# A change to a kernel

A Trainium2 kernel in raw Bass. Each change is traced through the code before it is run; then its result is given, and at the end why.

## The inputs

From the reference program:

~~~python
D_MODEL = 1024
BATCH = 1
SEQ = 512
DEPTH = 1
DEC_BATCH = 8
DEC_SEQ = 1
PAST_LEN = 2048
PAGE_SIZE = 128
HEAD_DIM = 64
HEADS_A = 8
DILATED_CONFIGS = ((128, 1), (512, 4), (2048, 16))
WINDOW_A = 2048
HEADS_B = 8
KV_HEADS_B = 2
GROUP_B = HEADS_B // KV_HEADS_B
WINDOW_B = 128
BLOCK = 128
ROPE_THETA = 10000.0
NORM_EPS = 1e-6
NEG_INF = -1e30
SCALE = HEAD_DIM ** -0.5
WIDTH_A = HEADS_A * HEAD_DIM
WIDTH_B = HEADS_B * HEAD_DIM
KV_WIDTH_B = KV_HEADS_B * HEAD_DIM
IN_WIDTHS = (WIDTH_A, WIDTH_A, WIDTH_A, WIDTH_B, KV_WIDTH_B, KV_WIDTH_B, D_MODEL, D_MODEL)
D_IN = sum(IN_WIDTHS)
SPLIT_POINTS = tuple(int(v) for v in np.cumsum(IN_WIDTHS)[:-1])
N_KEYS = 128
N_EXPERTS = N_KEYS * N_KEYS
PEER_HEADS = 8
PEER_TOPK = 16
PEER_HALF = 128
PEER_QUERY_DIM = 2 * PEER_HALF
PEER_CHUNK = 128
kernel_name = 'hybrid_dilated_swa_peer_step'
_drawn_inputs = setup_inputs
def setup_inputs(seed: int = 0) -> dict:
    key = jax.random.key(seed)
    ks = jax.random.split(key, 20)
    def nrm(k, shape, scale):
        return jax.random.normal(k, shape, jnp.float32) * scale
    win_a = min(WINDOW_A, PAST_LEN)
    win_b = min(WINDOW_B, PAST_LEN)
    return {
        'x_prompt': nrm(ks[0], (BATCH, SEQ, D_MODEL), 1.0),
        'x_sample': nrm(ks[1], (DEC_BATCH, DEC_SEQ, D_MODEL), 1.0),
        'cache_a_k': nrm(ks[2], (DEPTH, DEC_BATCH, win_a, HEADS_A, HEAD_DIM), 1.0),
        'cache_a_v': nrm(ks[3], (DEPTH, DEC_BATCH, win_a, HEADS_A, HEAD_DIM), 1.0),
        'cache_b_k': nrm(ks[4], (DEPTH, DEC_BATCH, win_b, KV_HEADS_B, HEAD_DIM), 1.0),
        'cache_b_v': nrm(ks[5], (DEPTH, DEC_BATCH, win_b, KV_HEADS_B, HEAD_DIM), 1.0),
        'norm_mix': 1.0 + nrm(ks[6], (DEPTH, D_MODEL), 0.1),
        'w_in': nrm(ks[7], (DEPTH, D_MODEL, D_IN), D_MODEL ** -0.5),
        'w_branch_a': nrm(ks[8], (DEPTH, WIDTH_A, D_MODEL), WIDTH_A ** -0.5),
        'w_branch_b': nrm(ks[9], (DEPTH, WIDTH_B, D_MODEL), WIDTH_B ** -0.5),
        'w_out': nrm(ks[10], (DEPTH, D_MODEL, D_MODEL), D_MODEL ** -0.5),
        'sink_b': nrm(ks[11], (DEPTH, HEADS_B), 0.5),
        'norm_ffn': 1.0 + nrm(ks[12], (DEPTH, D_MODEL), 0.1),
        'w_peer_q': nrm(ks[13], (DEPTH, D_MODEL, PEER_HEADS * PEER_QUERY_DIM), D_MODEL ** -0.5),
        'peer_sub_keys': nrm(ks[14], (DEPTH, 2, N_KEYS, PEER_HALF), PEER_HALF ** -0.5),
        'peer_u': nrm(ks[15], (DEPTH, N_EXPERTS, D_MODEL), D_MODEL ** -0.5),
        'peer_v': nrm(ks[16], (DEPTH, N_EXPERTS, D_MODEL), 0.5),
        'norm_final': 1.0 + nrm(ks[17], (D_MODEL,), 0.1),
    }
def setup_inputs(seed=0):
    import zlib
    import numpy as np
    out = dict(_drawn_inputs(seed))
    spreads = {}
    factors = {'sink_b': 7.301}
    for name, (base, spread) in spreads.items():
        noise = np.random.default_rng([zlib.crc32(name.encode()), seed]).standard_normal(out[name].shape)
        drawn = base * np.exp(spread * noise) if base else spread * noise
        out[name] = __import__('jax').numpy.asarray(drawn.astype(out[name].dtype))
    for name, factor in factors.items():
        out[name] = (out[name] * factor).astype(out[name].dtype)
    return out
~~~

## The kernel

This version passes the check below. Parts that the changes do not touch are left out, as marked.

~~~python
import numpy as np
import concourse.bass as bass
from concourse import mybir
from contextlib import ExitStack
P = 128
D = 1024
KO = D // P
SEQ, DEC, PAST = 512, 8, 2048
TILES = SEQ // P
SAMPLE = TILES
ALL = TILES + 1
HD, HA, HB, KVB = 64, 8, 8, 2
NH = HA + HB
WA, WB, WK = HA * HD, HB * HD, KVB * HD
QA, KA, VA, QB, KB, VB = 0, WA, 2 * WA, 3 * WA, 3 * WA + WB, 3 * WA + WB + WK
ZW = 3 * WA + WB + 2 * WK
# ... lines 17 to 20 left out
CHUNK = 512
NK, PH, TOPK = 128, 8, 16
SLOTS = PH * TOPK
# ... lines 24 to 30 left out
QUAD = 4
GATES = 4 * ALL
SLOT0, LAG = 29, 5
G = 2
R = P // G
NHEADS = TILES * PH
UQ = (TILES * SLOTS + DEC) // QUAD
TILE_Q = SLOTS // QUAD
SQ = 124
S0 = SQ * QUAD
RANK = {0: 0, 1: 1, 2: 2, SAMPLE: 3, 3: 4}
def prompt_slot(s):
    return s if s < S0 else s - DEC if s >= S0 + DEC else None
def asked(p):
# ... lines 45 to 50 stand in the diff
LAGS = {"query": 0, "query_out": 0, "score": 1, "score_out": 1, "lists": 3, "sums": 4, "pick": 5, "spread": 6, "weigh": 7, "index": 8}
# ... lines 52 to 58 stand in the diff
    plan = [[] for _ in range(SLOT0 + UQ + LAG + 7)]
    def put(x, *piece):
        plan[x].append(piece)
# ... lines 62 to 96 left out
    for t, (a, b, c, d, e) in {0: (17, 18, 19, 19, 20), 1: (38, 39, 41, 42, 43), 2: (55, 56, 58, 74, 75),
                               SAMPLE: (70, 71, 73, 76, 77), 3: (72, 73, 75, 78, 79)}.items():
        put(a, "branches", t, 0)
        put(b, "branches", t, 1)
        put(c, "merged", t)
# ... lines 102 to 119 stand in the diff
        put(SLOT0 + q + 4, "gelu", n)
        put(SLOT0 + q + 4, "wq", n)
        put(SLOT0 + q + LAG, "turn_w", n)
# ... lines 123 to 127 left out
    for i in range(3):
        put(SLOT0 + SQ + 2 + LAG + 1 + i, "finish", SAMPLE, i)
    return plan
PLAN = layout()
# ... lines 132 to 150 stand in the diff
CHAIN = ("square", "norm", "hidden", "query", "query_out", "score", "score_out", "lists", "sums", "pick")
def beside(x, pieces):
    names = [p[0] for p in pieces]
# ... lines 154 to 156 left out
def other_order(x, pieces, beside):
    if beside == "chain":
        return sorted(pieces, key=lambda p: 0 if p[0] in CHAIN else 1)
    return sorted(pieces, key=lambda p: 3 if beside and p[0] in ATT else 1 if x and p[0] == "gate" else FIRST.get(p[0], 2))
PE_PLAN = [tensor_order(pieces, beside(x, pieces)) for x, pieces in enumerate(PLAN)]
PLAN = [other_order(x, pieces, beside(x, pieces)) for x, pieces in enumerate(PLAN)]
# ... lines 163 to 193 stand in the diff
    f32, u32 = mybir.dt.float32, mybir.dt.uint32
    ALU, ACT, AX = mybir.AluOpType, mybir.ActivationFunctionType, mybir.AxisListType
    q_scratch = nc.dram_tensor("q_scratch", (DEC, WA + WB), f32).ap()
    g_scratch = nc.dram_tensor("g_scratch", (DEC, 2 * D), f32).ap()
    with ExitStack() as ctx:
        def sb(name, shape, dt=f32):
            return ctx.enter_context(nc.sbuf_tensor(name, shape, dt))
        KTW, KBTW = (WA // P) * SEQ, KVB * SEQ
        arena = sb("arena", [P, ALL * ZW + KTW + KBTW])
        GT = sb("GT", [P, ALL, 2 * D])
        WR = sb("WR", [P, 16 * D])
        XS = sb("XS", [P, KO * ALL * P])
        PP = sb("PP", [P, 2 * D])
        GF = sb("GF", [P, 2 * D])
        ident = sb("ident", [P, P])
        skT = sb("skT", [P, 2, NK])
# ... lines 210 to 220 left out
        idG = sb("idG", [P, R])
# ... lines 222 to 235 left out
        Z = arena[:, 0:ALL * ZW].rearrange("p (t n) -> p t n", t=ALL)
# ... lines 237 to 243 left out
        oT_2d = [Z[:, t, 0:D] for t in range(TILES)]
# ... lines 245 to 263 left out
        w_mix = w_ring
        mT = oT + [KD[:, 0:KO * DEC].rearrange("p (k n) -> p k n", k=KO)]
        gate_a = [GT[:, t, 0:D] for t in range(TILES)] + [Z[:, 1, 0:D]]
# ... lines 267 to 276 stand in the diff
        Ssc = XS[:, D + 512:2 * D].rearrange("p (b c n) -> p b c n", b=2, c=2)
        eF = GF[:, 768:768 + SLOTS]
        topv = GF[:, 896:960].rearrange("p (b c k) -> p b c k", b=2, c=2)
# ... lines 280 to 290 stand in the diff
        hss, hstd, hrstd = stats[:, 72:73], stats[:, 73:74], stats[:, 74:75]
        yss, ysum, ystd, yrstd = stats[:, 76:78], stats[:, 78:79], stats[:, 79:80], stats[:, 80:81]
        gsum, grec = stats[:, 82:84], stats[:, 84:86]
        nm_s, den_s, rden_s, es_s = stats[:, 86:88], stats[:, 88:90], stats[:, 92:94], stats[0:64, 94:95]
        epsc = stats[:, 90:91]
        pair = ctx.enter_context(nc.psum_tensor("bank0", [P, 2 * CHUNK], f32))
        bank = [pair[:, 0:CHUNK], pair[:, CHUNK:2 * CHUNK]]
        bank += [ctx.enter_context(nc.psum_tensor(f"bank{i}", [P, CHUNK], f32)) for i in range(2, 8)]
        held = pair[:, :]
        acc = [bank[6:8], bank[2:4]]
        S = {}
        def sem(name):
            S[name] = ctx.enter_context(nc.semaphore(name))
# ... lines 304 to 310 stand in the diff
                  "ystat", "ysum", "ystd", "gexp_in", "gexp", "chosen", "listed", "gated", "y_ready",
                  "id_in", "es_in", "es_out", "es_in_s", "es_out_s", "sg", "swm", "tT", "kd", "eps", "g_out", "ga_in", "gb_in",
                  "eV", "vi", "wS", "sel", "copies_b", "held"):
            sem(n)
        y_out = [sem(f"y_out{t}") for t in range(ALL)]
# ... lines 316 to 322 stand in the diff
        w_in_v = w_in.rearrange("(k p) n -> p k n", p=P)
        w_a_v = w_a.rearrange("(k p) n -> p k n", p=P)
        w_b_v = w_b.rearrange("(k p) n -> p k n", p=P)
        w_o_v = w_o.rearrange("(k p) n -> p k n", p=P)
        w_pq_v = w_pq.rearrange("(k p) n -> p k n", p=P)
# ... lines 328 to 330 left out
        def misc_bank(*item):
            return 4 + MISC[item] % 2
        def filled(eng, *item):
            eng.wait_ge(full[misc_bank(*item)], MISC0 + MISC[item] // 2 + 1)
            return bank[misc_bank(*item)]
        def emptied(eng, *item):
            eng.wait_ge(free[misc_bank(*item)], MISC0 + MISC[item] // 2 + 1)
# ... lines 338 to 344 left out
        def _(sp):
# ... lines 346 to 398 left out
            for t in range(TILES):
                sp.wait_ge(S["rot"], t + 1)
                rows = slice(t * P, (t + 1) * P)
                sp.dma_start(akp[rows, :], Z[:, t, KA:KA + WA]).then_inc(stored[t], 16)
                sp.dma_start(avp[rows, :], Z[:, t, VA:VA + WA]).then_inc(stored[t], 16)
                if t == TILES - 1:
                    sp.dma_start(bkp, Z[:, t, KB:KB + WK]).then_inc(stored[t], 16)
                    sp.dma_start(bvp, Z[:, t, VB:VB + WK]).then_inc(stored[t], 16)
            def branch_weights(batch, c):
# ... lines 408 to 411 left out
                cols = slice(c * CHUNK, (c + 1) * CHUNK)
                sp.dma_start(w_mix[c][:, 0:4, :], w_a_v[:, :, cols]).then_inc(S[f"ab_in{c}"], 16)
                sp.dma_start(w_mix[c][:, 4:8, :], w_b_v[:, :, cols]).then_inc(S[f"ab_in{c}"], 16)
# ... lines 415 to 431 stand in the diff
                present(kv[b % 2], S[f"kv_in{b % 2}"], aks, bks, b)
                sp.dma_start(qbc[b % 2], q_scratch[b, :].partition_broadcast(P)).then_inc(S[f"q_in{b % 2}"], 16)
# ... lines 434 to 438 left out
            def answer(t):
                sp.wait_ge(S["y_ready"], RANK[t] + 1)
                sp.dma_start(y_p[t * P:(t + 1) * P, :], resid[t]).then_inc(y_out[t], 16)
# ... lines 442 to 457 left out
            sp.dma_start(g_scratch, GT[0:DEC, SAMPLE, :]).then_inc(S["g_out"], 16)
            sp.wait_ge(S["sW"], 2)
            sp.dma_start(gffn, g_ffn.partition_broadcast(P)).then_inc(S["gffn_in"], 16)
# ... lines 461 to 515 stand in the diff
            sp.dma_start(y_s, resid[SAMPLE][0:DEC, :]).then_inc(y_out[SAMPLE], 16)
            answer(3)
            for t in range(ALL):
# ... lines 519 to 524 left out
        def _(pool):
            nc.gpsimd.memset(GT[:, SAMPLE, 0:D], 0.0).then_inc(S["x_zero"], 1)
# ... lines 527 to 530 left out
            pool.wait_ge(S["w_in0"], 16)
            for b in range(DEC):
                for src, dst in ((cak, aks), (cav, avs)):
# ... lines 534 to 536 left out
                    nc.gpsimd.dma_start(dst[b, n:PAST - 1, :], src[b, n + 1:PAST, :]).then_inc(S["copies"], 16)
# ... lines 538 to 552 left out
            def fetch_u(s):
                p = prompt_slot(s)
                if s == S0:
                    pool.wait_ge(S["tT"], 1)
# ... lines 557 to 560 left out
                if U_OLD[s] is not None:
                    pool.wait_ge(S["u_used"], U_OLD[s] + 1)
                elif U_AT[s] == 4:
                    pool.wait_ge(S["u_used"], SLOTS)
                elif U_AT[s] == 5:
                    pool.wait_ge(y_out[0], 16)
                elif U_AT[s] == 6:
                    pool.wait_ge(S["held"], 1)
# ... lines 569 to 574 stand in the diff
                if s == 0:
                    filled(pool, "sample_back", 0)
                p = prompt_slot(s)
                if p is not None and p % TOPK == 0:
                    pool.wait_ge(S["vi"], p // TOPK + 1)
                if V_OLD[s] is not None and s % G == 0:
# ... lines 581 to 590 stand in the diff
            for pieces in PLAN:
                for piece in pieces:
                    if piece[0] == "quad":
# ... lines 594 to 601 left out
        def _(act):
# ... lines 603 to 607 left out
            act.wait_ge(S["stat"], ALL)
# ... lines 609 to 623 left out
            def evac(dst, *item, blocks=4, cols=P):
                b = filled(act, *item)
                nc.scalar.activation(dst, b[:, 0:blocks * P].rearrange("p (k n) -> p k n", n=P)[:, :, 0:cols], ACT.Copy)\
                    .then_inc(free[misc_bank(*item)], 1)
# ... lines 628 to 649 left out
            for pieces in PLAN:
                for stage, *at in pieces:
# ... lines 652 to 713 left out
                    elif stage == "sample_turn":
# ... lines 715 to 719 left out
                        last.then_inc(free[misc_bank("sample_turn", 0)], 1)
                    elif stage == "sample_back":
                        act.wait_ge(S["sO"], DEC)
                        nc.scalar.activation(sOb[0:64, :], bank[6][0:64, :], ACT.Copy).then_inc(S["sB"], 1)
                        nc.scalar.activation(sOb[64:P, 3 * P:4 * P], bank[6][64:P, 0:WK], ACT.Copy).then_inc(S["sB"], 1)
# ... lines 725 to 728 left out
                    elif stage == "square":
                        t = at[0]
                        emptied(act, "out", t, 0, 0)
# ... lines 732 to 752 stand in the diff
                        if n >= 2:
                            act.wait_ge(S["listed"], n - 1)
                        evac(Ssc[:, h % 2, :, :], "score", t, h, 0, blocks=2)
# ... lines 756 to 760 left out
                    elif stage == "finish" and at[1] == 0:
                        t = at[0]
                        n, b = (P if t < TILES else DEC), acc[t % 2]
                        act.wait_ge(S["v_used"], (S0 + DEC) // G if t == SAMPLE else (asked(SLOTS * t + SLOTS - 1) + 1) // G)
# ... lines 765 to 773 left out
        def _(pe):
            pe.wait_ge(S["id_in"], 32)
            def transpose_x(m):
                pe.wait_ge(x_in[m], 16)
                for half in range(2):
                    if m:
                        pe.wait_ge(free[half], m)
                    for k in range(4):
                        col = (4 * half + k) * P
# ... lines 783 to 816 left out
            def take(*item):
                i = MISC[item]
                pe.wait_ge(free[4 + i % 2], MISC0 + i // 2)
                return bank[4 + i % 2], full[4 + i % 2]
            def transposes(src, blocks, *item):
                b, landed = take(*item)
                for k in range(blocks):
                    last = nc.tensor.transpose(b[:, k * P:(k + 1) * P], src[:, k * P:(k + 1) * P], ident[:, :])
                last.then_inc(landed, 1)
# ... lines 826 to 843 left out
            def values(t, hd):
# ... lines 845 to 849 left out
                turned, n = turn_at(t, hd)
# ... lines 851 to 871 left out
            def quad(q):
# ... lines 873 to 892 left out
                if t == SAMPLE:
                    pe.wait_ge(S["swm"], 1)
                    for j in range(QUAD):
                        s = QUAD * v + j
                        pe.wait_ge(v_landed[V_AT[s]], 16 * V_FILL[s])
# ... lines 898 to 900 left out
                        if j % G == G - 1:
                            last.then_inc(S["v_used"], 1)
                    return
                pe.wait_ge(S["diag"], p // QUAD + 1)
                for first in range(0, QUAD, G):
                    for j in range(G):
                        s = QUAD * v + first + j
                        pe.wait_ge(v_landed[V_AT[s]], 16 * V_FILL[s])
# ... lines 909 to 915 stand in the diff
            for pieces in PE_PLAN:
                for stage, *at in pieces:
                    if stage == "quad":
                        quad(at[0])
                    elif stage == "gate":
                        c, m = 4 + at[0] // ALL, Z_ORDER[at[0] % ALL]
                        pe.wait_ge(S[f"w_in{c % 2}"], 16 * (c // 2 + 1 + c % 2))
                        b, landed = take("gate", at[0], 0)
# ... lines 924 to 929 left out
                        last.then_inc(landed, 1)
                    elif stage == "gate_sum":
                        c = at[0]
                        emptied(pe, "gate", c * ALL, 0)
                        b, landed = take("gate_sum", c, 0)
                        nc.tensor.matmul(b[0:DEC, :], sel[:, :], GT[:, SAMPLE, c * CHUNK:(c + 1) * CHUNK], start=True, stop=True)\
                            .then_inc(landed, 1)
# ... lines 937 to 965 left out
                    elif stage == "sample_soft":
                        pe.wait_ge(S["qk"], DEC)
                        b, landed = take("sample_soft", 0)
# ... lines 969 to 971 left out
                        b, landed = take("sample_soft", 1)
# ... lines 973 to 977 left out
                    elif stage == "sample_turn":
                        pe.wait_ge(S["sW"], 2)
                        b, landed = take("sample_turn", 0)
# ... lines 981 to 985 left out
                    elif stage == "sample_back":
                        pe.wait_ge(S["sB"], 2)
                        b, landed = take("sample_back", 0)
# ... lines 989 to 992 left out
                    elif stage == "branches":
# ... lines 994 to 1002 left out
                        for br in range(2):
                            b, landed = take("branches", t, c, br)
# ... lines 1005 to 1007 left out
                            last.then_inc(landed, 1)
                    elif stage == "merged":
                        t = at[0]
                        n = P if t < TILES else DEC
                        pe.wait_ge(S["merged"], 2 * MIX_ORDER[t] + 2)
                        for half in range(2):
                            b, landed = take("merged", t, half)
                            for k in range(4):
                                col = (4 * half + k) * P
                                last = nc.tensor.transpose(b[:, k * P:k * P + n], gate_a[t][0:n, col:col + P], ident[0:n, 0:n])
                            last.then_inc(landed, 1)
                    elif stage == "out":
# ... lines 1020 to 1024 left out
                        b, landed = take("out", t, c, 0)
                        for k in range(KO):
                            last = nc.tensor.matmul(b[0:n, :], mT[t][:, k, 0:n], w_mix[c][:, k, :],
                                                    start=(k == 0), stop=(k == KO - 1))
# ... lines 1029 to 1059 stand in the diff
                            b, landed = take("rows", at[0], c)
                            nc.tensor.matmul(b[:, :], ident[0:DEC, at[0]:at[0] + 1].to_broadcast([DEC, P]),
                                             hidden[SAMPLE][0:DEC, c * CHUNK:(c + 1) * CHUNK], start=True, stop=True).then_inc(landed, 1)
                    elif stage == "sample_turn_lists":
                        pe.wait_ge(S["gated"], ALL * PH)
                        for i, src in enumerate((eF, gate_all[:, SAMPLE % 2, :])):
                            b, landed = take("sample_turn_lists", i)
                            nc.tensor.transpose(b[:, 0:P], src, ident[:, :]).then_inc(landed, 1)
        @block.vector
        def _(dve):
# ... lines 1070 to 1077 left out
            for m in range(ALL):
                for half in range(2):
                    dve.wait_ge(full[half], m + 1)
# ... lines 1081 to 1123 left out
            def normalise(t, br):
# ... lines 1125 to 1142 left out
                i, _ = values_at(t, br)
# ... lines 1144 to 1192 left out
            def sample_own():
                b = filled(dve, "sample_back", 0)
                for r in range(2):
                    rows = slice(HD * r, HD * r + HD)
# ... lines 1197 to 1275 left out
            def hold(t):
                for i in range(2):
                    emptied_scores = nth(TILES - 1, NH - 2 + i) + 1
                    dve.wait_ge(free[i], emptied_scores)
                dve.wait_ge(S["u_used"], HELD_FROM[t] * QUAD)
                V_.tensor_copy(held, hidden[t]).then_inc(S["held"], 1)
                dve.wait_ge(S["held"], t)
            def quad(q):
                if q in HELD_FROM.values():
                    hold(q // TILE_Q)
                for j in range(QUAD):
# ... lines 1287 to 1290 left out
                    dve.wait_ge(u_landed[U_AT[s]], 16 * U_FILL[s])
                    p = prompt_slot(s)
                    if p is not None:
                        row = held if q >= HELD_FROM[1] else hidden[q // TILE_Q]
                        V_.scalar_tensor_tensor(u, u, 1.0, row, ALU.mult, ALU.mult,
                                                accum_out=dots[:, p // TOPK % 4, p % TOPK:p % TOPK + 1]).then_inc(S["u_used"], 1)
                    else:
# ... lines 1298 to 1304 stand in the diff
                    dve.wait_ge(S["tT"], 2)
                    dve.wait_ge(S["eps"], 2)
                    V_.tensor_tensor(WM[:, :, :].rearrange("p a b -> p (a b)")[:, 0:64:9], sdots[:, 1, :], gateT[:, :], ALU.mult)\
                        .then_inc(S["swm"], 1)
            def index(t, h):
                n = PH * t + h
                dve.wait_ge(S["eV"], n + 1)
                if t >= 2:
                    dve.wait_ge(S["v_used"], (SLOTS * (t - 2) + TOPK * (h + 1)) // G)
                V_.tensor_copy(eVu[t % 2][:, h * TOPK:(h + 1) * TOPK], eV[:, n % 2, :]).then_inc(S["vi"], 1)
            def weights(n):
# ... lines 1316 to 1318 left out
                V_.tensor_tensor(gelus[:, n % 4, :], gelus[:, n % 4, :], gate_all[:, n // PH % 2, h * TOPK:(h + 1) * TOPK], ALU.mult)\
                    .then_inc(S["w"], 1)
# ... lines 1321 to 1329 stand in the diff
            for pieces in PLAN:
                for stage, *at in pieces:
# ... lines 1332 to 1342 left out
                    elif stage == "turned":
# ... lines 1344 to 1346 left out
                        for c in range(2):
                            V_.tensor_copy(KD.rearrange("p (g c d) -> p g c d", g=KVB, c=2)[:, :, c, :],
                                           Z[:, t, KB:KB + WK].rearrange("p (g d) -> p g d", g=KVB)).then_inc(S["kd"], 1)
# ... lines 1350 to 1380 left out
                        V_.tensor_tensor(ga, ga, gb, ALU.add).then_inc(S["merged"], 1)
                    elif stage == "out":
# ... lines 1383 to 1387 left out
                        V_.tensor_tensor(r, r, b[0:n, :], ALU.add).then_inc(free[misc_bank("out", t, c, 0)], 1)
                    elif stage == "norm":
                        t = at[0]
                        dve.wait_ge(S["hstd"], t + 1)
                        if t == 0:
                            dve.wait_ge(S["gffn_in"], 16)
                        mark(V_.reciprocal(hrstd, hstd))
                        settle()
                        V_.scalar_tensor_tensor(hidden[t], resid[t], hrstd, gffn, ALU.mult, ALU.mult).then_inc(S["hn"], 1)
# ... lines 1397 to 1403 left out
                        weigh(*at)
                    elif stage == "sample_turn_lists":
# ... lines 1406 to 1411 stand in the diff
                        dve.wait_ge(S["ystat"], 2 * RANK[t] + 2)
                        V_.tensor_tensor(ysum[0:n, :], yss[0:n, 0:1], yss[0:n, 1:2], ALU.add).then_inc(S["ysum"], 1)
                    elif stage == "finish" and at[1] == 2:
# ... lines 1415 to 1417 left out
                        if t == 0:
                            dve.wait_ge(S["gfin_in"], 16)
# ... lines 1420 to 1458 left out
def kernel(**inputs):
# ... lines 1460 to 1465 left out
    for name, a in named:
        arrays[f"in_{name}_dram"] = a
        args.append(nc.dram_tensor(f"in_{name}_dram", a.shape, _mybir.dt.from_np(a.dtype), kind="ExternalInput").ap())
    for i, shape in enumerate(_OUTS):
        args.append(nc.dram_tensor(f"out_{i}_dram", shape, _mybir.dt.float32, kind="ExternalOutput").ap())
# ... lines 1471 to 1479 left out
~~~

## The check

Each version is built for the chip and then run in the instruction-level simulator with its race detector on. The run must end, and the outputs must be finite and agree with the reference within bounds. A version can fail by a data race, a semaphore race, a deadlock, NaN or inf, wrong values, a read of memory that it has not written, or a refusal by the build. The simulator fills memory that was never written with NaN and refuses most reads of bytes that still belong to an earlier tile.

## Change 1, to the kernel above

~~~diff
--- before.py
+++ after.py
@@ -45,6 +45,24 @@
     return p if p < S0 else p + DEC
 def asked_q(p):
     return asked(p * QUAD) // QUAD
+JOINT = 2
+COLS = 2 * P + DEC
+LATER = {3: slice(0, P), SAMPLE: slice(P, P + DEC)}
+def block_of(t, h):
+    return (h + (0, PH - 1, PH - 3)[t]) % PH
+def query_buffer(t, h):
+    return 1 if (t, h) == (1, PH - 2) or t == JOINT and h % 2 == 0 else 0
+QUERIES = [(t, h) for t in range(JOINT + 1) for h in range(PH)]
+def query_loads():
+    loads, held, count, user = {}, [None, None], [0, 0], [None, None]
+    for t, h in QUERIES:
+        b = query_buffer(t, h)
+        new = held[b] != block_of(t, h)
+        count[b] += new
+        loads[t, h] = (b, count[b], user[b] if new else None, new)
+        held[b], user[b] = block_of(t, h), (t, h)
+    return loads
+QUERY_LOADS = query_loads()
 HELD_FROM = {t: max(t * TILE_Q, 38) for t in range(1, TILES)}
 LAGS_FIRST = {"query": 0, "query_out": 0, "score": 1, "score_out": 1, "lists": 2, "sums": 3, "pick": 4, "spread": 5, "weigh": 5,
               "index": 6}
@@ -52,7 +70,7 @@
 def head_at(t, h):
     if t == 0:
         return (24, 27, 31, 34, 38, 41, 44, 46)[h]
-    return SLOT0 + {1: 20, 2: 51, 3: 75, SAMPLE: 99}[t] + {1: 4, SAMPLE: 2}.get(t, 3) * h
+    return SLOT0 + {1: 20, 2: 55, 3: 76, SAMPLE: 99}[t] + {1: 4, SAMPLE: 2}.get(t, 3) * h
 def slot_of(i):
     return i if i < 18 else 17 + (i - 17) // 2 if i < 23 else i - 3
 def layout():
@@ -102,18 +120,19 @@
         put(d, "out", t, 0)
         put(e, "out", t, 1)
     for t in range(ALL):
-        x = head_at(t, 0)
-        put(x - 4 if t > 1 else x - 3, "square", t)
-        put(x - 2, "norm", t)
-        put(x - 1, "hidden", t)
+        x = head_at(min(t, JOINT), 0)
+        a, b, c = {0: (3, 2, 1), 1: (3, 2, 1), 2: (8, 7, 6), 3: (4, 3, 2), SAMPLE: (3, 2, 1)}[t]
+        put(x - a, "square", t)
+        put(x - b, "norm", t)
+        put(x - c, "hidden", t)
         for h in range(PH):
             x = head_at(t, h)
             for stage, lag in (LAGS if t else LAGS_FIRST).items():
-                if t == SAMPLE and stage in ("spread", "index"):
+                if t == SAMPLE and stage in ("spread", "index") or t > JOINT and stage in ("query", "query_out"):
                     continue
                 put(x + lag - ((t, h) == (0, 0) and lag >= 2), stage, t, h)
     for b in range(DEC):
-        put(head_at(SAMPLE, PH - 1) + 1 + b, "rows", b)
+        put(head_at(SAMPLE, PH - 1) + 1 + b if b < DEC // 2 else SLOT0 + SQ, "rows", b)
     put(head_at(SAMPLE, PH - 1) + 8, "sample_turn_lists")
     for n in range(NHEADS):
         q = asked_q(4 * n)
@@ -132,19 +151,21 @@
 BIG = ("gate", "branches", "out", "query")
 USES = {"gate": 1, "gate_sum": 1, "turned": 4, "post": 2, "sample_soft": 2, "sample_turn": 1, "sample_back": 1, "branches": 2, "merged": 2, "out": 1,
         "hidden": 2, "query": 1, "score": 1, "rows": 2, "sample_turn_lists": 2}
+def uses_of(piece):
+    return 2 if piece[0] == "query" and piece[1] == JOINT else USES.get(piece[0], 0)
 def tensor_order(pieces, beside):
     head, rest, uses = [], [], 0
     for p in pieces:
-        if p[0] in BIG and uses + USES[p[0]] <= 2 and not any(r[0] in ("turned", "post", "merged", "hidden") for r in pieces):
+        if p[0] in BIG and uses + uses_of(p) <= 2 and not any(r[0] in ("turned", "post", "merged", "hidden") for r in pieces):
             head.append(p)
-            uses += USES[p[0]]
+            uses += uses_of(p)
         else:
             rest.append(p)
     if beside == "chain":
         return sorted(pieces, key=lambda p: 0 if p[0] in CHAIN else 1)
     if beside:
         two = sum(p[0] == "att" for p in rest) == 2
-        rest.sort(key=lambda p: 2 if p[0] == "quad" else 1 if two and p[0] == "att" else 0)
+        rest.sort(key=lambda p: 3 if p[0] == "rows" and p[1] >= DEC // 2 else 2 if p[0] == "quad" else 1 if two and p[0] == "att" else 0)
     return head + rest
 FIRST = {"quad": 0, "gelu": 1, "turn_w": 1, "wq": 2.5, "diag": 1, "index": 1, "square": 1}
 ATT = ("first", "att", "end")
@@ -163,31 +184,28 @@
 MISC = {}
 for _pieces in PE_PLAN:
     for _piece in _pieces:
-        for _j in range(USES.get(_piece[0], 0)):
+        for _j in range(uses_of(_piece)):
             MISC[_piece + (_j,)] = len(MISC)
 MISC0 = 5
 BATCHES = ((0,), (1,), (2, SAMPLE, 3))
 BATCH = {t: i for i, ts in enumerate(BATCHES) for t in ts}
 MIX_ORDER = {t: i for i, t in enumerate((0, 1, 2, SAMPLE, 3))}
-def ring(slots, buffers):
-    where, filled, before, last = [], [], [], {}
+def ring(slots, sizes):
+    order, where, filled, before, last = [], [], [], [], {}
     for s in range(slots):
-        b = buffers(s)
+        if s in sizes:
+            order = list(range(len(order), sizes[s])) + order
+        b = order.pop(0)
+        order.append(b)
         where.append(b)
         before.append(last.get(b))
         filled.append(where.count(b))
         last[b] = s
     return where, filled, before
-UR, VR = 8, 12
-WIDER_U, WIDER_V, WIDEST_V = 44 * QUAD, 56 * QUAD, 80 * QUAD
-def u_buffer(s):
-    return s % 4 if s < WIDER_U else s % 8
-def v_buffer(s):
-    if s < WIDER_V:
-        return s % 8
-    return (s - WIDER_V) % 10 if s < WIDEST_V else (s - WIDEST_V + 10) % 12
-U_AT, U_FILL, U_OLD = ring(TILES * SLOTS + DEC, u_buffer)
-V_AT, V_FILL, V_OLD = ring(TILES * SLOTS + DEC, v_buffer)
+UR, VR = 12, 16
+U_AT, U_FILL, U_OLD = ring(TILES * SLOTS + DEC, {0: 4, 44 * QUAD: 8, 80 * QUAD: UR})
+V_AT, V_FILL, V_OLD = ring(TILES * SLOTS + DEC, {0: 8, 56 * QUAD: 12, 78 * QUAD: VR})
+D_AT, _, D_OLD = ring(TILES * TILE_Q, {0: 4, 60: 6})
 def hybrid_step_kernel(nc, x_p, x_s, cak, cav, cbk, cbv, g_mix, w_in, w_a, w_b, w_o, sink, g_ffn, w_pq, subk,
                        pu, pv, g_fin, masks_d, rope_d, sbias_d, ident_d, iota_d,
                        y_p, y_s, akp, avp, bkp, bvp, aks, avs, bks, bvs):
@@ -267,10 +285,10 @@
         gate_b = [GT[:, t, D:2 * D] for t in range(TILES)] + [Z[:, 2, D:2 * D]]
         hidden, resid = gate_a, gate_b
         w_q0 = GT[:, SAMPLE, :].rearrange("p (k n) -> p k n", k=KO)
-        wide = [WR[:, j * 2 * D:(j + 1) * 2 * D] for j in range(4)] + [arena[:, ALL * ZW:ALL * ZW + 2 * D], PP[:, :]]
-        w_q = [w_q0] + [a.rearrange("p (k n) -> p k n", k=KO) for a in wide]
-        w_q7 = [a.rearrange("p (k n) -> p k n", k=4) for a in (arena[:, ALL * ZW + 2 * D:ALL * ZW + 3 * D],
-                                                               arena[:, SAMPLE * ZW:SAMPLE * ZW + D])]
+        w_q = [w_q0, PP[:, :].rearrange("p (k n) -> p k n", k=KO)]
+        hn_joint = arena[:, ALL * ZW:ALL * ZW + KO * COLS].rearrange("p (k n) -> p k n", k=KO)
+        LQ = COLS - P
+        q_later = WR[:, 0:PH * 2 * LQ].rearrange("p (h c n) -> p h c n", h=PH, c=2)
         gfin, gffn = Z[:, 3, D:2 * D], GF[:, D:2 * D]
         hnT = XS[:, 0:D].rearrange("p (k n) -> p k n", k=KO)
         qpT = XS[:, D:D + 512].rearrange("p (b c n) -> p b c n", b=2, c=2)
@@ -280,11 +298,16 @@
         topi = GF[:, 960:1024].bitcast(u32).rearrange("p (b c k) -> p b c k", b=2, c=2)
         U = [XS[:, (2 + j) * D:(3 + j) * D] for j in range(3)] + [Z[:, 0, 0:D]]
         U += [hidden[0], resid[0], hidden[1], O]
+        U += [PP[:, 0:D], PP[:, D:2 * D]] + [arena[:, ALL * ZW + j * D:ALL * ZW + (j + 1) * D] for j in range(2)]
         V = [WR[:, (8 + j) * D:(9 + j) * D] for j in range(8)]
-        V += [oT_2d[2], oT_2d[3], hidden[2], resid[1]]
-        diag = [Z[:, j // 2, QB + j % 2 * 4 * R:QB + (j % 2 + 1) * 4 * R].rearrange("p (s c) -> p s c", s=4) for j in range(4)]
+        V += [oT_2d[2], oT_2d[3], WR[:, PH * 2 * LQ:PH * 2 * LQ + D], arena[:, SAMPLE * ZW:SAMPLE * ZW + D]]
+        V += [hidden[2], resid[1], GT[:, SAMPLE, 0:D], GT[:, SAMPLE, D:2 * D]]
+        blocks = [Z[:, j // 2, QB + j % 2 * 4 * R:QB + (j % 2 + 1) * 4 * R] for j in range(4)]
+        blocks += [Z[:, t, 2 * D:2 * D + 4 * R] for t in (2, 3)]
+        diag = [a.rearrange("p (s c) -> p s c", s=4) for a in blocks]
         eVu = [Z[:, t, 2 * D:2 * D + SLOTS].bitcast(u32) for t in range(2)]
-        hbc = [WR[:, j * D:(j + 1) * D] for j in range(DEC)]
+        HBC = DEC // 2
+        hbc = [WR[:, (HBC + j) * D:(HBC + j + 1) * D] for j in range(HBC)]
         yjunk = [Z[:, c, VA:VA + CHUNK] for c in range(2)]
         ss, std, rstd = stats[:, 0:5], stats[:, 5:10], stats[:, 10:15]
         nm, den, rden, es = stats[:, 16:32], stats[:, 32:48], stats[:, 48:64], stats[:, 64:72]
@@ -304,7 +327,7 @@
             return S[name]
         full = [sem(f"full{i}") for i in range(8)]
         free = [sem(f"free{i}") for i in range(8)]
-        for n in ("const_in", "w_in0", "w_in1", "ab_in0", "ab_in1", "out_in0", "out_in1", "wq0_in", "gffn_in", "gfin_in",
+        for n in ("const_in", "w_in0", "w_in1", "ab_in0", "ab_in1", "out_in0", "out_in1", "gffn_in", "gfin_in",
                   "x_zero", "copies", "stat", "std", "rstd", "rot", "rot_s", "probs", "pv", "onorm", "merged",
                   "dve", "kvzero", "q_out", "kv_in0", "kv_in1", "q_in0", "q_in1", "v_in0", "v_in1", "v_in2",
                   "qk", "sP", "sE", "sW", "sO", "sB", "sT", "sZ", "hn", "hstat", "hstd", "u_used", "v_used", "gelu", "w", "diag",
@@ -316,7 +339,7 @@
         stored = [sem(f"stored{t}") for t in range(TILES)]
         x_in = [sem(f"x_in{t}") for t in range(ALL)]
         u_landed = [sem(f"u_landed{j}") for j in range(UR)]
-        wq_in = [sem(f"wq_in{h}") for h in range(PH)]
+        wq_in = [sem(f"wq_in{b}") for b in range(2)]
         x_again_in = [sem(f"x_again{t}") for t in range(ALL)]
         v_landed = [sem(f"v_landed{j}") for j in range(VR)]
         block = ctx.enter_context(nc.Block())
@@ -415,17 +438,18 @@
             def out_weights(batch, c):
                 filled(sp, "branches", BATCHES[batch][-1], c, 1)
                 sp.dma_start(w_mix[c], w_o_v[:, :, c * CHUNK:(c + 1) * CHUNK]).then_inc(S[f"out_in{c}"], 16)
-            def query_weights(n):
-                if n:
-                    filled(sp, "query", (n - 1) // PH, (n - 1) % PH, 0)
-                h = n % PH
-                sp.dma_start(w_q0, w_pq_v[:, :, 2 * h * P:(2 * h + 2) * P]).then_inc(S["wq0_in"], 16)
+            def query_weights(t, h):
+                b, _, user, new = QUERY_LOADS[t, h]
+                if not new:
+                    return
+                if user is not None:
+                    filled(sp, "query", *user, 1 if user[0] == JOINT else 0)
+                n = block_of(t, h)
+                sp.dma_start(w_q[b], w_pq_v[:, :, 2 * n * P:(2 * n + 2) * P]).then_inc(wq_in[b], 16)
             def x_again(t):
                 sp.wait_ge(S["merged"], 2 * MIX_ORDER[t] + 2)
                 n = P if t < TILES else DEC
                 sp.dma_start(gate_b[t][0:n, :], x_p[t * P:(t + 1) * P, :] if t < TILES else x_s).then_inc(x_again_in[t], 16)
-            def kept_weights(h):
-                sp.dma_start(w_q[h], w_pq_v[:, :, 2 * h * P:(2 * h + 2) * P]).then_inc(wq_in[h], 16)
             def keys(b):
                 sp.wait_ge(S["qk"], b - 1)
                 past(kv[b % 2], S[f"kv_in{b % 2}"], cak, cbk, b)
@@ -461,55 +485,45 @@
             out_weights(0, 0)
             out_weights(0, 1)
             sp.wait_ge(S["g_out"], 16)
-            query_weights(0)
+            query_weights(0, 0)
             x_again(0)
             branch_weights(1, 0)
             branch_weights(1, 1)
             values(3)
             values(4)
-            query_weights(1)
+            query_weights(0, 1)
             values(5)
             values(6)
-            query_weights(2)
+            query_weights(0, 2)
             values(7)
-            for n in range(3, 6):
-                query_weights(n)
+            for h in range(3, 6):
+                query_weights(0, h)
             out_weights(1, 0)
             out_weights(1, 1)
             x_again(1)
-            query_weights(6)
-            query_weights(7)
+            query_weights(0, 6)
+            query_weights(0, 7)
             branch_weights(2, 0)
             branch_weights(2, 1)
             sp.dma_start(gate_a[SAMPLE][0:DEC, :], g_scratch[:, 0:D]).then_inc(S["ga_in"], 16)
-            query_weights(PH)
-            query_weights(PH + 1)
-            query_weights(PH + 2)
+            for h in range(4):
+                query_weights(1, h)
             x_again(2)
-            query_weights(PH + 3)
-            query_weights(PH + 4)
-            sp.wait_ge(S["onorm"], 2 * TILES - 1)
-            kept_weights(5)
-            filled(sp, "query", 1, 4, 0)
-            kept_weights(0)
+            query_weights(1, 4)
+            query_weights(1, 5)
             sp.wait_ge(S["onorm"], 2 * TILES)
-            kept_weights(6)
-            for half in range(2):
-                sp.dma_start(w_q7[half], w_pq_v[:, 4 * half:4 * half + 4, 14 * P:16 * P]).then_inc(wq_in[7], 16)
+            query_weights(1, 6)
             sp.dma_start(gate_b[SAMPLE][0:DEC, :], g_scratch[:, D:2 * D]).then_inc(S["gb_in"], 16)
             sp.wait_ge(stored[3], 64)
             sp.dma_start(gfin, g_fin.partition_broadcast(P)).then_inc(S["gfin_in"], 16)
+            query_weights(1, 7)
             answer(0)
             x_again(SAMPLE)
             out_weights(2, 0)
             out_weights(2, 1)
             x_again(3)
-            filled(sp, "out", 3, 0, 0)
-            kept_weights(1)
-            kept_weights(2)
-            filled(sp, "out", 3, 1, 0)
-            kept_weights(3)
-            kept_weights(4)
+            for h in range(PH):
+                query_weights(JOINT, h)
             answer(1)
             answer(2)
             sp.wait_ge(S["y_ready"], RANK[SAMPLE] + 1)
@@ -569,6 +583,8 @@
                 elif U_AT[s] == 7:
                     emptied(pool, "post", TILES - 1, 0)
                     emptied(pool, "post", TILES - 1, 1)
+                elif U_AT[s] >= 8:
+                    filled(pool, "query", JOINT, PH - 1, 1)
                 pool.nop(nofuse=True)
                 gather(U[U_AT[s]], pu, expert(s), u_landed[U_AT[s]])
             def fetch_v(s):
@@ -581,10 +597,12 @@
                     pool.wait_ge(S["v_used"], V_OLD[s] // G + 1)
                 elif V_OLD[s] is None and V_AT[s] in (8, 9):
                     filled(pool, "out", (2, 3)[V_AT[s] - 8], 1, 0)
-                elif V_AT[s] == 10 and V_OLD[s] is None:
+                elif V_AT[s] == 12 and V_OLD[s] is None:
                     pool.wait_ge(S["held"], 2)
-                elif V_AT[s] == 11 and V_OLD[s] is None:
+                elif V_AT[s] == 13 and V_OLD[s] is None:
                     pool.wait_ge(y_out[1], 16)
+                elif V_AT[s] >= 14 and V_OLD[s] is None:
+                    filled(pool, "query", JOINT, PH - 1, 1)
                 if s % G == 0:
                     pool.nop(nofuse=True)
                 gather(V[V_AT[s]], pv, expert_v(s), v_landed[V_AT[s]])
@@ -732,21 +750,35 @@
                         emptied(act, "out", t, 1, 0)
                         if t == 1:
                             filled(act, "query", 0, PH - 1, 0)
+                        if t > JOINT:
+                            act.wait_ge(S["hn"], t)
                         nc.scalar.activation(hidden[t] if t >= 2 else XS[:, 0:D], resid[t], ACT.Square, accum_out=hss).then_inc(S["hstat"], 1)
                         act.wait_ge(S["hstat"], t + 1)
                         nc.scalar.activation(hstd, hss, ACT.Sqrt, bias=epsc, scale=1.0 / D).then_inc(S["hstd"], 1)
                     elif stage == "hidden":
-                        evac(hnT[:, 0:4, :], "hidden", at[0], 0)
-                        evac(hnT[:, 4:8, :], "hidden", at[0], 1)
+                        t = at[0]
+                        n = P if t < TILES else DEC
+                        col = {2: 0, 3: P, SAMPLE: 2 * P}.get(t)
+                        dst = hnT if t < JOINT else hn_joint[:, :, col:col + n]
+                        evac(dst[:, 0:4, :], "hidden", t, 0, cols=n)
+                        evac(dst[:, 4:8, :], "hidden", t, 1, cols=n)
                     elif stage == "rows":
-                        filled(act, "query", SAMPLE, PH - 1, 0)
+                        if at[0] >= HBC:
+                            act.wait_ge(S["u_used"], S0 + at[0] - HBC + 1)
                         for c in range(2):
                             b = filled(act, "rows", at[0], c)
-                            nc.scalar.activation(hbc[at[0]][:, c * CHUNK:(c + 1) * CHUNK], b[:, :], ACT.Copy)\
+                            nc.scalar.activation(hbc[at[0] % HBC][:, c * CHUNK:(c + 1) * CHUNK], b[:, :], ACT.Copy)\
                                 .then_inc(free[misc_bank("rows", at[0], c)], 1)
                     elif stage == "query_out":
                         t, h = at
-                        evac(qpT[:, h % 2, :, :], "query", t, h, 0, blocks=2)
+                        if t < JOINT:
+                            evac(qpT[:, h % 2, :, :], "query", t, h, 0, blocks=2)
+                        else:
+                            for c in range(2):
+                                b = filled(act, "query", t, h, c)
+                                nc.scalar.activation(qpT[:, h % 2, c, :], b[:, 0:P], ACT.Copy)
+                                nc.scalar.activation(q_later[:, h, c, :], b[:, P:COLS], ACT.Copy)\
+                                    .then_inc(free[misc_bank("query", t, h, c)], 1)
                     elif stage == "score_out":
                         t, h = at
                         n = PH * t + h
@@ -909,7 +941,7 @@
                     for c in range(2):
                         for j in range(G):
                             s = QUAD * v + first + j
-                            last = nc.tensor.matmul(b[c][R * j:R * j + R, :], diag[p // QUAD % 4][:, s % 4, :],
+                            last = nc.tensor.matmul(b[c][R * j:R * j + R, :], diag[D_AT[p // QUAD]][:, s % 4, :],
                                                     V[V_AT[s]][:, c * CHUNK:(c + 1) * CHUNK],
                                                     start=False, stop=prompt_slot(s) % SLOTS >= SLOTS - G, skip_group_check=True)
                     last.then_inc(S["v_used"], 1)
@@ -1029,31 +1061,41 @@
                         last.then_inc(landed, 1)
                     elif stage == "hidden":
                         t = at[0]
+                        n = P if t < TILES else DEC
                         pe.wait_ge(S["hn"], t + 1)
-                        transposes(hidden[t][:, 0:CHUNK], 4, "hidden", t, 0)
-                        transposes(hidden[t][:, CHUNK:D], 4, "hidden", t, 1)
+                        for half in range(2):
+                            b, landed = take("hidden", t, half)
+                            for k in range(4):
+                                col = (4 * half + k) * P
+                                last = nc.tensor.transpose(b[:, k * P:k * P + n], hidden[t][0:n, col:col + P], ident[0:n, 0:n])
+                            last.then_inc(landed, 1)
                     elif stage == "query":
                         t, h = at
-                        ring = PH * t + h < PH + 5
-                        if ring:
-                            pe.wait_ge(S["wq0_in"], 16 * (PH * t + h + 1))
-                        elif t <= 2:
-                            pe.wait_ge(wq_in[h], 16 if h < PH - 1 else 32)
-                        emptied(pe, "hidden", t, 0)
-                        emptied(pe, "hidden", t, 1)
+                        i, loads, _, _ = QUERY_LOADS[t, h]
+                        pe.wait_ge(wq_in[i], 16 * loads)
+                        for m in (t,) if t < JOINT else (2, 3, SAMPLE):
+                            emptied(pe, "hidden", m, 0)
+                            emptied(pe, "hidden", m, 1)
                         b, landed = take("query", t, h, 0)
                         for c in range(2):
+                            if t == JOINT and c == 1:
+                                b, landed = take("query", t, h, 1)
                             for k in range(KO):
-                                weights = w_q0[:, k, :] if ring else w_q[h][:, k, :] if h < PH - 1 else w_q7[k // 4][:, k % 4, :]
-                                last = nc.tensor.matmul(b[:, c * P:(c + 1) * P], weights[:, c * P:(c + 1) * P], hnT[:, k, :],
+                                out, rows = (b[:, c * P:(c + 1) * P], hnT[:, k, :]) if t < JOINT else (b[:, 0:COLS], hn_joint[:, k, :])
+                                last = nc.tensor.matmul(out, w_q[i][:, k, c * P:(c + 1) * P], rows,
                                                         start=(k == 0), stop=(k == KO - 1))
-                        last.then_inc(landed, 1)
+                            if t == JOINT or c == 1:
+                                last.then_inc(landed, 1)
                     elif stage == "score":
                         t, h = at
-                        emptied(pe, "query", t, h, 0)
+                        n = P if t < TILES else DEC
+                        emptied(pe, "query", min(t, JOINT), h, 0)
+                        if t >= JOINT:
+                            emptied(pe, "query", JOINT, h, 1)
                         b, landed = take("score", t, h, 0)
                         for c in range(2):
-                            last = nc.tensor.matmul(b[:, c * P:(c + 1) * P], qpT[:, h % 2, c, :], skT[:, c, :], start=True, stop=True)
+                            q = qpT[:, h % 2, c, :] if t <= JOINT else q_later[:, h, c, LATER[t]]
+                            last = nc.tensor.matmul(b[0:n, c * P:(c + 1) * P], q, skT[:, c, :], start=True, stop=True)
                         last.then_inc(landed, 1)
                     elif stage == "rows":
                         for c in range(2):
@@ -1298,7 +1340,7 @@
                         b = s - S0
                         emptied(dve, "rows", b, 0)
                         emptied(dve, "rows", b, 1)
-                        V_.scalar_tensor_tensor(u, u, 1.0, hbc[b], ALU.mult, ALU.mult,
+                        V_.scalar_tensor_tensor(u, u, 1.0, hbc[b % HBC], ALU.mult, ALU.mult,
                                                 accum_out=sdots[:, 0, b:b + 1]).then_inc(S["u_used"], 1)
                 if q == SQ + 3:
                     dve.wait_ge(S["sg"], 1)
@@ -1321,9 +1363,9 @@
             def diagonals(n, j):
                 v = 4 * n + j
                 dve.wait_ge(S["wS"], n + 1)
-                if v >= 4:
-                    dve.wait_ge(S["v_used"], (asked(QUAD * (v - 3) - 1) + 1) // G)
-                V_.tensor_tensor(diag[v % 4], idG[:, :].unsqueeze(1).to_broadcast([P, 4, R]),
+                if D_OLD[v] is not None:
+                    dve.wait_ge(S["v_used"], (asked(QUAD * (D_OLD[v] + 1) - 1) + 1) // G)
+                V_.tensor_tensor(diag[D_AT[v]], idG[:, :].unsqueeze(1).to_broadcast([P, 4, R]),
                                  wS[:, n % 2, 4 * j:4 * j + 4].unsqueeze(2).to_broadcast([P, 4, R]), ALU.mult)\
                     .then_inc(S["diag"], 1)
             late_head = [piece for piece in PLAN[SLOT0 - 1] if piece[0] == "att"][-1]
@@ -1406,6 +1448,9 @@
                         for i, dst in enumerate((idxT, gateT)):
                             b = filled(dve, "sample_turn_lists", i)
                             V_.tensor_copy(dst[:, :], b[:, 0:DEC]).then_inc(S["tT"], 1)
+                        dve.wait_ge(S["tT"], 2)
+                        for i in range(2):
+                            dve.sem_inc(free[misc_bank("sample_turn_lists", i)], 1)
                     elif stage == "finish" and at[1] == 1:
                         t = at[0]
                         n = P if t < TILES else DEC
~~~

### Trace

1. Hunks in order.
- Tables: `JOINT`, `COLS`, `block_of`, `QUERY_LOADS`.
- `head_at`: tile 2 from 51 to 55, tile 3 from 75 to 76.
- `layout`: square/norm/hidden of tiles 2, 3 and SAMPLE before one joint query; rows 4..7 at `SLOT0 + SQ`.
- `uses_of`: two banks for a joint query; new sort key for late rows.
- `ring`: growing rings U 4/8/12, V 8/12/16, diag 4/6.
- Aliases: `w_q` of two buffers, `hn_joint`, `q_later`, new U, V, diag, four `hbc`.
- Semaphores: `wq0_in` gone, `wq_in` two.
- SP: query loads reordered.
- Pool: waits for U 8..11 and V 12..15.
- ACT: hn wait, hidden/query_out/rows. PE: diag, hidden, query, score. DVE: `hbc[b % HBC]`, diagonals, `sem_inc`.

2. Query loads by hand. Tile 0 loads blocks 0..7 into buffer 0, counts 1..8. (1,0) is block 7, already held, count 8. (1,1)..(1,5) are blocks 0..4, counts 9..13. (1,6) is block 5 in buffer 1, count 1. (1,7) is block 6 in buffer 0, count 14. (2,0) and (2,1) reuse blocks 5 and 6. Then (2,2) gives buffer 1 count 2, (2,3) buffer 0 count 15, and so on to (2,7), count 17. Each new load waits `filled(sp, "query", *user, ...)` of the buffer's last user, so one DMA per semaphore is in flight and `16 * loads` is exact. All eight blocks appear once per tile; permuted heads only reorder a sum. Closed.

3. SP order: can a load block something PE needs earlier? (1,5) waits query (1,4) at x=65, then `onorm`, gb_in and gfin follow. (1,7) waits query (1,5) at x=69, before `answer(0)`. U[5] now first fills at s=177 (q=44, x=73) and waits `y_out[0]`; DVE at x=69 needs only q=40, already issued by Pool. No cycle. The joint loads precede `answer(1)`; the last waits query (2,5) at x=99. V[13] (s=313, q=78) needs `y_out[1]`, and x=99 needs only q=70. Closed.

4. Aliases. COLS = 264, LQ = 136, `q_later` = 8*2*136 = 2176 columns, WR[0:2176]. V[10] is WR[2176:3200], `hbc` WR[4096:8192], V[0..7] from 8192: disjoint. WR's lower half appears to be the mix weights (`w_mix = w_ring`, definition left out); their last reader would be out(3) at x=78, 79. The joint query on PE comes later and ACT waits for it, so `q_later` is ordered. V[10], V[11] carry no wait, but s=225 takes V[9], whose `filled(pool, "out", 3, 1, 0)` Pool passes before s=226. `hn_joint` is 2112 of the 3072 KT and KBT columns. Closed.

5. Late users of weights. U[8], U[9] are PP, U[10], U[11] overlap `hn_joint`, V[14], V[15] are `w_q0`. All wait `filled(pool, "query", JOINT, PH - 1, 1)`, the last joint matmul at x=105. The TensorE page of the Trainium skill states that matmuls complete in program order, so earlier readers are done too. U grows at q=80 (x=109), V[14] is at s=314; PE at x=105 needs neither. V[12]=hidden[2] waits held 2, after `hold(2)` has copied it. Closed.

6. Ring pairs. V grows at 224 to [8..11, 0..7] and at 312 to [12..15, ...]; both are even, so pairs stay aligned and waiting at `s % G == 0` on `V_OLD[s] // G + 1` covers both members. Diag grows at block 60 into Z[:, 2/3, 2048:2304], ending exactly at ZW. Z[:,3,KB..] is stored by DMA; `sp.wait_ge(stored[3], 64)` precedes gfin, and DVE waits gfin_in at finish 0, well before block 60. Reuse waits on `asked(QUAD * (D_OLD[v] + 1) - 1)`, the old formula at distance 4. Closed.

7. Joint chain. x: square 76, 80, 81; norm 77, 81, 82; hidden 78, 82, 83; query 84; out(3) at 78, 79. At x=81 ACT's square SAMPLE waits hn >= 4, from DVE norm 3 in the same x. Could DVE wait on ACT first? Norm 3 needs square 3 from x=80. Gelu n=12 is at 81, but DVE's wq sorts at 2.5, after norm at 2; turn_w 12 comes at 82. No printed cycle.

8. Joint query. out `b[:, 0:COLS]` is 264 fp32, within one 512-column bank; the second take gives the other bank, matching `uses_of` = 2. ACT issues two copies per bank and increments on the second; ScalarE's queue is strict FIFO per the PSUM page of the Trainium skill, so the bank is released after both. qpT[h%2] is rewritten after query (2,h), which follows score (2,h-2) on PE. Closed.

9. SAMPLE scores write `b[0:n]`, n = 8, while `evac(Ssc..., blocks=2)` reads all 128 partitions. Partitions 8..127 hold older results of bank 4 or 5: written and finite. The lists are transposed and only `b[:, 0:DEC]` is kept. Harmless unless non-finite, which no printed line makes.

10. Heads (2,7) and (3,0): 29+55+21 = 105 and 29+76 = 105. They share every x. Numbers are n=23 and n=24. Ssc and topv are doubled, gsum has two columns, eV and wS use n%2; qpT against q_later differ. `listed >= n - 1` for n=24 asks 23 and lists(22) is at 105, score_out at 106. Is the scratch between sums (both at 109) and pick (both at 110) doubled? If single, sums(24) would overwrite before pick(23). The sums and pick bodies are left out, so this stays open.

11. Neighbours: index(22) at 110 shares x with pick(24), and index(23) at 113 with pick(25). If eV is made in spread, that comes at 111 and 114, later. The deciding body is left out.

12. Rows. Rows 0..3 are at 143..146, lists at 150, rows 4..7 at 153. PE's take for row 4 needs the list banks freed: the new `wait_ge(S["tT"], 2)` then two `sem_inc`s supply both, after the copies have completed. ACT's row 4 waits u_used >= S0+1, so hbc[0] has been read. DVE quad 124 needs only rows 0..3 and sorts first; quad 125 needs rows 4..7, one x later. PE puts late rows after its quad. hidden[SAMPLE] = Z[:,1,0:D] is not in the U or V lists. No cycle, and free counts stay in MISC order.

13. Weighing. No printed line gives a race, a deadlock or an illegal operand. The riskiest printed access is Pool's gather into U[10], U[11] over `hn_joint`, closed by the wait on the last joint query. The remaining risk is the shared x of heads 23 and 24; a single sums scratch would give wrong values. The forecast is a pass.

Verdict before the run: it passes the check (chance of passing: 64 in 100).

### Result

The version passed the check. It also gave the right result on a Trainium2 chip.

## Why change 1 passed

A near version deadlocked:

~~~text
DeadlockException: Deadlock detected!
simulate(): machine quiescent with 39 timeline(s) still parked — deadlock:
  Core 0: ACT waits for PE, PE waits for ACT.
  Core 0: ACT is stuck at I-6477 (Activation, kernel.py:770): full4 (Sem104) is 97 and must be >= 98. PE
~~~

From that version to this one:

~~~diff
--- before.py
+++ after.py
@@ -1449,4 +1449,7 @@
                             b = filled(dve, "sample_turn_lists", i)
                             V_.tensor_copy(dst[:, :], b[:, 0:DEC]).then_inc(S["tT"], 1)
+                        dve.wait_ge(S["tT"], 2)
+                        for i in range(2):
+                            dve.sem_inc(free[misc_bank("sample_turn_lists", i)], 1)
                     elif stage == "finish" and at[1] == 1:
                         t = at[0]
~~~

The place most likely to break is bank reuse after the list transposes. `take` makes PE wait for `free[4 + i % 2]` to reach `MISC0 + i // 2`, so every misc item must release its bank if another take on that bank follows.

In the kernel before change 1, all `rows` preceded `sample_turn_lists`. The lists were the last takes in the printed order, so DVE's two copies could increment only `tT`. Change 1 puts rows 4..7 at `SLOT0 + SQ` (153), after the lists at 150. The row take after a list on that bank therefore needs its release.

The new `dve.wait_ge(S["tT"], 2)` and two `dve.sem_inc` lines give it, after both copies have completed. This rule comes from the code.

The near version lacks only those lines. Its message has ACT needing `full4` at 98 with 97 present: 98 is `MISC0 + 92 + 1`, one bank-4 item after 97. Likely 97 is the list and 98 is row 4's half. PE would then wait for `free4` at 97 while it stays at 96, so it never fills the bank and ACT parks. The message's kernel.py:770 is ACT's `rows` copy into `hbc`, so 98 is a row's half, but it names neither the PE instruction nor the row's number; its "PE waits for ACT" likely reflects who normally raises `free4`, while the missing increment was DVE's.

The trace in hindsight. The forecast was right. Step 12 decided it: it saw that "PE's take for row 4 needs the list banks freed" and found the wait on `tT` at 2 and the two `sem_inc` lines, which are exactly what the near version lacks. Step 13 ranked the gather over `hn_joint` and the shared heads above this place. Step 4 leaned on the left-out `w_ring`, and steps 10 and 11 on the left-out sums, pick and spread bodies. The pass, with the right result on a chip, settles those doubts as to outcome: the shared x of heads 23 and 24 gives no wrong values.

To carry over. When a change moves a user of a counted bank ring behind what used to be the last user, check that the former last user releases its bank, since it may never have needed to.
